# FFN hidden phase: operands, first weights and scratch rows moved into tiles of pools that are already open

A Trainium2 kernel in Tile, reviewed for correctness before it was run.

## The reference

~~~python
import math
import jax, jax.numpy as jnp
from jax import lax
import numpy as np
D_MODEL = 1024
BATCH = 1
SEQ = 1024
DEPTH = 1
CHUNK = 64
Q_BLOCK = 128
HEAD_DIM = 64
N_RET_HEADS = 8
N_FOX_HEADS = 8
RET_WIDTH = N_RET_HEADS * HEAD_DIM
FOX_WIDTH = N_FOX_HEADS * HEAD_DIM
MIX_WIDTH = RET_WIDTH + FOX_WIDTH
N_MEM = 256
N_XATTN_HEADS = 4
XATTN_HEAD_DIM = D_MODEL // N_XATTN_HEADS
D_FF = -(-8 * D_MODEL // (3 * 256)) * 256
ROPE_BASE = 10000.0
EPS = 1e-6
NEG_INF = -1e30
IN_SIZES = (RET_WIDTH, RET_WIDTH, RET_WIDTH, RET_WIDTH, FOX_WIDTH, FOX_WIDTH, FOX_WIDTH, N_FOX_HEADS)
IN_WIDTH = sum(IN_SIZES)
kernel_name = "hymba_retention_fox_hybrid_block"
def _split_points(sizes):
    pts, acc = [], 0
    for s in sizes[:-1]:
        acc += s
        pts.append(acc)
    return pts
def rmsnorm(x, g):
    xf = x.astype(jnp.float32)
    y = xf * lax.rsqrt(jnp.mean(xf * xf, axis=-1, keepdims=True) + EPS)
    return (y * g.astype(jnp.float32)).astype(x.dtype)
def head_group_norm(x, g):
    xf = x.astype(jnp.float32)
    mu = jnp.mean(xf, axis=-1, keepdims=True)
    xc = xf - mu
    var = jnp.mean(xc * xc, axis=-1, keepdims=True)
    return (xc * lax.rsqrt(var + EPS) * g.astype(jnp.float32)).astype(x.dtype)
def rotary(x, pos):
    d = x.shape[-1]
    inv_freq = ROPE_BASE ** (-jnp.arange(0, d, 2, dtype=jnp.float32) / d)
    ang = pos[:, None] * inv_freq[None, :]
    cos = jnp.cos(ang)[:, None, :].astype(x.dtype)
    sin = jnp.sin(ang)[:, None, :].astype(x.dtype)
    x1, x2 = x[..., : d // 2], x[..., d // 2:]
    return jnp.concatenate([x1 * cos - x2 * sin, x1 * sin + x2 * cos], axis=-1)
def chunk_retention(q, k, v):
    B, T, H, d = q.shape
    dv = v.shape[-1]
    nc = T // CHUNK
    dt = q.dtype
    log_g = jnp.log(1.0 - 2.0 ** (-5.0 - jnp.arange(H, dtype=jnp.float32)))
    idx = jnp.arange(CHUNK, dtype=jnp.float32)
    intra_decay = jnp.exp(log_g[:, None, None] * jnp.abs(idx[:, None] - idx[None, :])).astype(dt)
    q_decay = jnp.exp(log_g[None, :] * (idx[:, None] + 1.0)).astype(dt)
    k_decay = jnp.exp(log_g[None, :] * (CHUNK - 1.0 - idx[:, None])).astype(dt)
    chunk_decay = jnp.exp(log_g * CHUNK).astype(dt)[:, None, None]
    qc = (q * (d ** -0.5)).reshape(B, nc, CHUNK, H, d)
    kc = k.reshape(B, nc, CHUNK, H, d)
    vc = v.reshape(B, nc, CHUNK, H, dv)
    scores = jnp.einsum('bnihd,bnjhd->bnhij', qc, kc) * intra_decay
    intra = jnp.einsum('bnhij,bnjhe->bnihe', scores, vc)
    kv = jnp.einsum('bnjhd,bnjhe->nbhde', kc * k_decay[:, :, None], vc)
    def step(state, kv_c):
        return state * chunk_decay + kv_c, state
    _, s_prev = lax.scan(step, jnp.zeros((B, H, d, dv), kv.dtype), kv)
    inter = jnp.einsum('bnihd,nbhde->bnihe', qc * q_decay[:, :, None], s_prev)
    return (intra + inter).reshape(B, T, H, dv)
def forgetting_attention(q, k, v, log_f):
    B, T, H, d = q.shape
    F = jnp.cumsum(log_f, axis=1).transpose(0, 2, 1)
    qh = (q * (d ** -0.5)).transpose(0, 2, 1, 3)
    kh = k.transpose(0, 2, 1, 3)
    vh = v.transpose(0, 2, 1, 3)
    qpos = jnp.arange(Q_BLOCK)
    outs = []
    for blk in range(T // Q_BLOCK):
        q0 = blk * Q_BLOCK
        kend = q0 + Q_BLOCK
        logits = jnp.einsum('bhqd,bhkd->bhqk', qh[:, :, q0:kend], kh[:, :, :kend]).astype(jnp.float32)
        logits = logits + F[:, :, q0:kend, None] - F[:, :, None, :kend]
        causal = (q0 + qpos)[:, None] >= jnp.arange(kend)[None, :]
        logits = jnp.where(causal, logits, NEG_INF)
        p = jax.nn.softmax(logits, axis=-1).astype(v.dtype)
        outs.append(jnp.einsum('bhqk,bhkd->bhqd', p, vh[:, :, :kend]))
    return jnp.concatenate(outs, axis=2).transpose(0, 2, 1, 3)
def memory_cross_attention(hn, mem, w_xq, w_xkv, g_mem, g_xq, g_xk, w_xo):
    B, T, _ = hn.shape
    M = mem.shape[1]
    q = (hn @ w_xq).reshape(B, T, N_XATTN_HEADS, XATTN_HEAD_DIM)
    q = rmsnorm(q, g_xq)
    kv = rmsnorm(mem, g_mem) @ w_xkv
    k, v = jnp.split(kv, 2, axis=-1)
    k = rmsnorm(k.reshape(B, M, N_XATTN_HEADS, XATTN_HEAD_DIM), g_xk)
    v = v.reshape(B, M, N_XATTN_HEADS, XATTN_HEAD_DIM)
    logits = jnp.einsum('bthd,bmhd->bhtm', q, k).astype(jnp.float32) * (XATTN_HEAD_DIM ** -0.5)
    p = jax.nn.softmax(logits, axis=-1).astype(v.dtype)
    o = jnp.einsum('bhtm,bmhd->bthd', p, v).reshape(B, T, D_MODEL)
    return o @ w_xo
def setup_inputs(seed: int = 0) -> dict:
    key = jax.random.key(seed)
    ks = jax.random.split(key, 24)
    f32 = jnp.float32
    D = D_MODEL
    def w(k, shape, fan_in):
        return jax.random.normal(k, shape, f32) * fan_in ** -0.5
    def gain(k, shape):
        return 1.0 + 0.02 * jax.random.normal(k, shape, f32)
    return {
        "x": jax.random.normal(ks[0], (BATCH, SEQ, D), f32),
        "mem": jax.random.normal(ks[1], (BATCH, N_MEM, D), f32),
        "g_mix": gain(ks[2], (DEPTH, D)),
        "w_in": w(ks[3], (DEPTH, D, IN_WIDTH), D),
        "b_forget": jax.random.uniform(ks[4], (DEPTH, N_FOX_HEADS), f32, 1.0, 4.0),
        "g_ret_out": gain(ks[5], (DEPTH, N_RET_HEADS, HEAD_DIM)),
        "g_fox_q": gain(ks[6], (DEPTH, HEAD_DIM)),
        "g_fox_k": gain(ks[7], (DEPTH, HEAD_DIM)),
        "w_out": w(ks[8], (DEPTH, MIX_WIDTH, D), MIX_WIDTH),
        "g_xattn": gain(ks[9], (DEPTH, D)),
        "w_xq": w(ks[10], (DEPTH, D, D), D),
        "w_xkv": w(ks[11], (DEPTH, D, 2 * D), D),
        "g_mem": gain(ks[12], (DEPTH, D)),
        "g_xq": gain(ks[13], (DEPTH, XATTN_HEAD_DIM)),
        "g_xk": gain(ks[14], (DEPTH, XATTN_HEAD_DIM)),
        "w_xo": w(ks[15], (DEPTH, D, D), D),
        "g_ffn": gain(ks[16], (DEPTH, D)),
        "w_gate": w(ks[17], (DEPTH, D, D_FF), D),
        "w_up": w(ks[18], (DEPTH, D, D_FF), D),
        "w_down": w(ks[19], (DEPTH, D_FF, D), D_FF),
    }
def reference(x, mem, g_mix, w_in, b_forget, g_ret_out, g_fox_q, g_fox_k, w_out,
              g_xattn, w_xq, w_xkv, g_mem, g_xq, g_xk, w_xo,
              g_ffn, w_gate, w_up, w_down):
    B, T, _ = x.shape
    pos = jnp.arange(T, dtype=jnp.float32)
    splits = _split_points(IN_SIZES)
    h = x
    for l in range(DEPTH):
        hn = rmsnorm(h, g_mix[l])
        proj = hn @ w_in[l]
        rq, rk, rv, rg, fq, fk, fv, ff = jnp.split(proj, splits, axis=-1)
        rq = rotary(rq.reshape(B, T, N_RET_HEADS, HEAD_DIM), pos)
        rk = rotary(rk.reshape(B, T, N_RET_HEADS, HEAD_DIM), pos)
        ret = chunk_retention(rq, rk, rv.reshape(B, T, N_RET_HEADS, HEAD_DIM))
        ret = head_group_norm(ret, g_ret_out[l]).reshape(B, T, RET_WIDTH)
        ret = jax.nn.silu(rg) * ret
        fq = rmsnorm(fq.reshape(B, T, N_FOX_HEADS, HEAD_DIM), g_fox_q[l])
        fk = rmsnorm(fk.reshape(B, T, N_FOX_HEADS, HEAD_DIM), g_fox_k[l])
        log_f = jax.nn.log_sigmoid(ff.astype(jnp.float32) + b_forget[l].astype(jnp.float32))
        fox = forgetting_attention(fq, fk, fv.reshape(B, T, N_FOX_HEADS, HEAD_DIM), log_f)
        fox = fox.reshape(B, T, FOX_WIDTH)
        h = h + jnp.concatenate([ret, fox], axis=-1) @ w_out[l]
        h = h + memory_cross_attention(rmsnorm(h, g_xattn[l]), mem, w_xq[l], w_xkv[l],
                                       g_mem[l], g_xq[l], g_xk[l], w_xo[l])
        hn = rmsnorm(h, g_ffn[l])
        h = h + (jax.nn.silu(hn @ w_gate[l]) * (hn @ w_up[l])) @ w_down[l]
    return h
_drawn_inputs = setup_inputs
def setup_inputs(seed=0):
    import zlib
    import numpy as np
    out = dict(_drawn_inputs(seed))
    spreads = {}
    factors = {'g_mix': 2.878,
     'g_ret_out': 6.616,
     'g_fox_q': 8.0,
     'g_fox_k': 8.0,
     'g_xattn': 8.0,
     'g_mem': 8.0,
     'g_xq': 8.0,
     'g_xk': 8.0,
     'g_ffn': 11.866}
    for name, (base, spread) in spreads.items():
        noise = np.random.default_rng([zlib.crc32(name.encode()), seed]).standard_normal(out[name].shape)
        drawn = base * np.exp(spread * noise) if base else spread * noise
        out[name] = __import__('jax').numpy.asarray(drawn.astype(out[name].dtype))
    for name, factor in factors.items():
        out[name] = (out[name] * factor).astype(out[name].dtype)
    return out
~~~

## The kernel before

This version deadlocked:

~~~text
DeadlockException: Deadlock detected!
  line 1276, in kernel: nc = build({n: v.shape for n, v in m.items()})
  line 1267, in build: with tile.TileContext(nc) as tc:
~~~

Parts that the change does not touch are left out, as marked.

~~~python
import math
from contextlib import ExitStack
import numpy as np
import concourse.bacc as bacc
import concourse.bass as bass
import concourse.tile as tile
from concourse import mybir
from concourse.bass_utils import run_bass_kernel_spmd
F32 = mybir.dt.float32
F32R = mybir.dt.float32r
AF = mybir.ActivationFunctionType
ALU = mybir.AluOpType
AX = mybir.AxisListType
PSUM = bass.MemoryType.PSUM
DRAM = bass.MemoryType.DRAM
P = 128
D = 1024
T = 1024
NT = T // P
KC = D // P
HD = 64
NP_ = 4
RW = 512
M = 256
NX = 4
XD = 256
FF = 2816
NF_ = FF // P
ROPE_BASE = 10000.0
CHUNK = 64
EPS = 1e-6
BIG = 3.0e38
def shape_constants():
# ... lines 34 to 45 left out
    ang = (np.arange(T, dtype=np.float32)[:, None] * inv[None, :].astype(np.float32)).astype(np.float32)
    cs = np.stack([np.cos(ang.astype(np.float64)), np.sin(ang.astype(np.float64))], 1)
    cs = cs.reshape(NT, P, 2, HD // 2).transpose(1, 0, 2, 3)
    c = lambda a: np.ascontiguousarray(a.astype(np.float32))
    return {
        "c_ident": c(np.eye(P)),
        "c_dmask": c(dmask),
# ... lines 53 to 58 left out
NS = 3
NTP = 2
SLOW = 2.0
SLOW2 = 1.8
SLOW3 = 1.8
HOLD = 1.5
PREP = 3000.0
# ... lines 66 to 68 left out
GATE = 6000.0
SLACK = 1000.0
SMAX = 1750.0
XPREP = 2200.0
CONVT = 6000.0
P_W = -1000
P_TP = 200
P_EXP = -1000
P_ROT = -60
P_GATE = 0
P_FQK = 20
P_XA = 200
P_EV = 0
P_XS = 60
class Driver:
    def __init__(self):
        self.now = 0.0
        self.slow = SLOW
        self.threads = []
        self.slots = {}
    def spawn(self, gen, delay=0.0):
        self.threads.append([self.now + delay, None, gen])
    def _step(self, th):
        try:
            v = next(th[2])
        except StopIteration:
            return False
        if callable(v):
            th[1] = v
        else:
            cost, delay = v
            self.now += cost
            th[0], th[1] = self.now + delay * self.slow, None
        return True
    def _ready(self, th):
        return th[0] <= self.now and (th[1] is None or th[1]())
    def run(self, main):
        line = [self.now, None, main]
        while line is not None or self.threads:
            th = next((t for t in self.threads if self._ready(t)), None)
            if th is not None:
                if not self._step(th):
                    self.threads.remove(th)
            elif line is not None and self._ready(line):
                if not self._step(line):
                    line = None
# ... lines 115 to 122 left out
def trace(tc, a, out):
    nc = tc.nc
    ctx = ExitStack()
    drv = Driver()
    def pool(name, bufs=1, side="left", space=None, stack=None):
# ... lines 128 to 134 left out
        cm = tc.tile_pool(**kw)
        return (stack or ctx).enter_context(cm)
    mm, act, dve, pol, sp = nc.tensor, nc.scalar, nc.vector, nc.gpsimd, nc.sync
    prio = lambda n: tc.high_priority(offset=n)
    f32 = lambda t: t.bitcast(F32)
    TR = 109.0
    flip = lambda o, x: mm.transpose(o, x, ident)
    act.preload_act_table_set("natural_log_exp_and_others")
    NG = NT // 2
    dram = pool("scratch", space=DRAM)
    o_dram = [dram.tile([KC, P, 2 * P], F32, name=f"o_dram{g}") for g in range(NG)]
    o2_dram = [dram.tile([KC, P, 2 * P], F32, name=f"o2_dram{g}") for g in range(NG)]
    f_dram = dram.tile([8, T], F32, name="f_dram")
    GROUPS = [[list(range(f, f + n)), list(range(f + n, f + 2 * n))] for f, n in ((0, 3), (6, 4), (14, 4))]
    a_dram = [[dram.tile([len(fs), P, T], F32, name=f"a_dram{g}_{i}") for i, fs in enumerate(h)] for g, h in enumerate(GROUPS)]
    h_dram = dram.tile([NT, P, D], F32, name="h_dram")
    base = pool("base")
    raws = pool("raws", 3)
    ident = base.tile([P, P], F32, name="ident")
    sm = pool("small", 2)
    ps = pool("ps", 1, space=PSUM)
    ps_mm = lambda: ps.tile([P, 512], F32, name="ps_mm", tag="mm", bufs=2)
    ps_s = lambda: ps.tile([P, 512], F32, name="ps_s", tag="s", bufs=NS)
    ps_tp = lambda: ps.tile([P, 4, P], F32, name="ps_tp", tag="tp", bufs=NTP)
    ps_pv = lambda: ps.tile([P, 512], F32, name="ps_pv", tag="pv", bufs=1)
    take_s = lambda hold: drv.take("s", NS, hold)
    take_tp = lambda hold: drv.take("tp", NTP, hold)
    halves_stack = ExitStack()
    halves = pool("halves", 1, stack=halves_stack)
    half = lambda i, shape, name: halves.tile(shape, F32R, name=name, tag=f"half{i}", bufs=1)
    LW = ExitStack()
    wA = pool("wA", 5, stack=LW)
    big = pool("big", 1, stack=LW)
    more = [None]
    bt = lambda i, shape, name: (big if i < 8 else more[0]).tile(shape, F32R, name=name, tag=f"b{i}", bufs=1)
    W_AT, CONV_AT = (0, 2, 4), (6, 8, 10)
    hn_last = [half(i, [P, 4, 1024], "hn_last") for i in range(2)]
    cvn = [0]
    def conv_pair(shape, names):
        i = CONV_AT[cvn[0] % 3]
        cvn[0] += 1
        return [bt(i + n, shape, name) for n, name in enumerate(names)]
    wcount = [-1]
    def split_w(raw, shape):
        n = wcount[0] % 8 if wcount[0] >= 0 else 7
        if n < 3:
            hi, lo = (bt(W_AT[n] + i, shape, name) for i, name in enumerate(("w_hi", "w_lo")))
        else:
            hi = wA.tile(shape, F32R, name="w_hi", tag="whi")
            lo = wA.tile(shape, F32R, name="w_lo", tag="wlo")
        if wcount[0] >= 0:
            wcount[0] += 1
        with prio(P_W):
            act.copy(hi, raw)
            dve.tensor_tensor(lo, raw, f32(hi), ALU.subtract)
        return hi, lo
    def fetch_rows(src, k2, width, segs):
        raw = raws.tile([P, 2, 520 if width > 512 else 512], F32, name="raw", tag="raw")
        v = src[k2 * 2 * P:(k2 + 1) * 2 * P, :].rearrange("(k p) c -> p k c", p=P)
        off = 0
        for c0, m, pitch, n in segs:
            if m == 1:
                sp.dma_start(raw[:, :, off:off + n], v[:, :, c0:c0 + n])
            else:
                s0 = c0 % pitch
                for k in range(2):
                    pieces = v[:, k, c0 - s0:c0 - s0 + m * pitch].rearrange("p (s c) -> p s c", s=m)[:, :, s0:s0 + n]
# ... lines 202 to 208 left out
    def load_full(src):
        return [load_cols(src, c) for c in range(2)]
    def prod3(o, xh, xl, wh, wl, first, last):
        mm.matmul(o, xh, wh, start=first, stop=False)
        mm.matmul(o, xh, wl, start=False, stop=False)
        mm.matmul(o, xl, wh, start=False, stop=last)
    def gemm(o, x, w, c0, c1):
        xh, xl = x
        for k in range(KC):
# ... lines 218 to 220 left out
    def rstd(ss, n, inv):
        ms = sm.tile([P, 8], F32, name="ms", tag="n_ms", bufs=3)[:, :n]
        y = sm.tile([P, 8], F32, name="y", tag="n_y", bufs=3)[:, :n]
        t = sm.tile([P, 8], F32, name="t", tag="n_t", bufs=3)[:, :n]
        r = sm.tile([P, 8], F32, name="r", tag="n_r", bufs=3)[:, :n]
# ... lines 226 to 242 left out
    def norm(xt, gbc, xs):
        ss = sm.tile([P, 1], F32, name="ss", tag="ss1")
# ... lines 245 to 264 left out
    FX = ExitStack()
    foxp = pool("fox", 1, side="right", stack=FX)
    RT = ExitStack()
    retp = pool("ret", 1, side="right", stack=RT)
    xts, hnT = {}, {}
    def x_load(t):
        xts[t] = foxp.tile([P, T], F32, name="xt", tag="s_sb", bufs=4)
        sp.dma_start(xts[t], a["x"][t * P:(t + 1) * P, :])
    def x_scale(t):
        xs = foxp.tile([P, 2, T], F32, name="xs", tag=("kst", "vst")[t % 2], bufs=1)[:, 0, :]
        norm(xts.pop(t), gmix, xs)
        return xs
    def x_parts(t, xs):
        if t < 4:
            hi, lo = (bt(2 * t + i, [P, KC, P], name) for i, name in enumerate(("hn_hi", "hn_lo")))
# ... lines 280 to 283 left out
    tri = retp.tile([P, P], F32, name="tri")
    gg = foxp.tile([P, 2, T], F32, name="gg", tag="fb", bufs=1)
# ... lines 286 to 294 left out
    dmask = retp.tile([P, 8, P], F32, name="dmask")
    gqt = retp.tile([P, NP_, P], F32, name="gqt")
    kdec = retp.tile([P, 8], F32, name="kdec")
    cdec = retp.tile([P, NP_], F32, name="cdec")
    cs = retp.tile([P, NT, 2, HD // 2], F32, name="cs")
    gret = retp.tile([P, NP_], F32, name="gret")
    state = [retp.tile([P, P], F32, name=f"state{i}") for i in range(2)]
    gqk = base.tile([P, 2], F32, name="gqk")
    bf = retp.tile([P, 8], F32, name="bf")
    ff = retp.tile([P, NT, 8], F32, name="ff")
# ... lines 305 to 320 left out
    RG = 2
    def ret_gate(p, g, ro, rg):
# ... lines 323 to 325 left out
        with prio(P_GATE):
            mu = sm.tile([P, nh], F32, name="mu", tag="mu")
            vs = sm.tile([P, nh], F32, name="vs", tag="vs")
# ... lines 329 to 331 left out
            sq = retp.tile([P, n, P], F32, name="sq", tag="sq", bufs=1)
# ... lines 333 to 346 left out
        ot = retp.tile([P, n, P], F32, name="ret_ot", tag="sq", bufs=1)
# ... lines 348 to 352 left out
    def ret_tile(p, t, v, rot, ro, prev):
# ... lines 354 to 358 left out
        qT = retp.tile([P, P], F32, name="qT", tag="qT", bufs=2)
        kT = retp.tile([P, P], F32, name="kT", tag="kT", bufs=2)
        act.copy(kT, tp[:, 1, :])
        dve.tensor_tensor(qT, tp[:, 0, :], gqt[:, p, :], ALU.mult)
        if t < NT - 1:
            k2 = retp.tile([P, 2, HD], F32, name="k2", tag="k2", bufs=2)
# ... lines 365 to 368 left out
        sm_ = retp.tile([P, 2, P], F32, name="sm_", tag="sm_", bufs=2)
# ... lines 370 to 433 left out
    def ret_main(c, p):
# ... lines 435 to 440 left out
        for t in range(NT):
            if t % RG == 0:
                ro = retp.tile([P, RG, P], F32, name="ro", tag="ro", bufs=2)
                rg = retp.tile([P, RG, P], F32, name="rg", tag="rg", bufs=3)
# ... lines 445 to 463 left out
            v = retp.tile([P, P], F32, name="v", tag="v", bufs=3)
# ... lines 465 to 472 left out
            with prio(P_ROT):
                ra = retp.tile([P, 4, 2, 32], F32, name="ra", tag="ra", bufs=1)
                rb = retp.tile([P, 4, 2, 32], F32, name="rb", tag="rb")
# ... lines 476 to 491 left out
    def forget_cumsum():
        z = ff.rearrange("p t h -> p (t h)")
        azlf = foxp.tile([P, 2, NT * 8], F32, name="azlf", tag="fd", bufs=2)
# ... lines 495 to 501 left out
        frow = foxp.tile([8, T], F32, name="frow", tag="s_sb", bufs=4)
# ... lines 503 to 517 left out
    S_CUTS = {1: [1], 2: [2], 3: [3], 4: [4], 5: [3, 2], 6: [3, 3], 7: [4, 3], 8: [4, 4]}
    tok = {"s_sb": 2, "pv": 1}
    def fox_group(p, g, h, qa, qb, kst, vst, fb):
# ... lines 521 to 523 left out
        for i in range(2):
            qt = 2 * g + i
            n = qt + 1
            s_sb = foxp.tile([P, T], F32, name="s_sb", tag="s_sb", bufs=4)
            fd = foxp.tile([P, P], F32, name="fd", tag="fd", bufs=2)
            pol.affine_select(fd, fb[:, h, qt * P:(qt + 1) * P], [[-1, P]], ALU.is_ge, 1.0e30, base=0, channel_multiplier=1)
            mins = sm.tile([P, 4], F32, name="mins", tag="mins")
# ... lines 531 to 552 left out
            sums = sm.tile([P, 2], F32, name="sums", tag="sums")
# ... lines 554 to 564 left out
        def transposes(jb):
# ... lines 566 to 573 left out
            ph = foxp.tile([P, 4, P], F32R, name="p_hi", tag="p_hi", bufs=2)
            pl = foxp.tile([P, 4, P], F32R, name="p_lo", tag="p_lo", bufs=2)
# ... lines 576 to 596 left out
        ot = foxp.tile([P, 256], F32, name="fox_ot", tag="fox_ot", bufs=2)
# ... lines 598 to 605 left out
    def fox_main(c, p):
# ... lines 607 to 609 left out
        kst = foxp.tile([P, 2, T], F32R, name="kst", tag="kst", bufs=1)
        vst = foxp.tile([P, 2, NT, P], F32R, name="vst", tag="vst", bufs=1)
        fb = foxp.tile([P, 2, T], F32, name="fb", tag="fb", bufs=1)
# ... lines 613 to 626 left out
        def prep(g, dups):
            yield 0.0, PREP
            qa = foxp.tile([P, 2, 2, P], F32R, name="qa", tag="qa", bufs=2)
            qb = foxp.tile([P, 2, 2, P], F32R, name="qb", tag="qb", bufs=2)
# ... lines 631 to 650 left out
        for g in range(NG):
            fqk = foxp.tile([P, 2, 256], F32, name="fqk", tag="fqk", bufs=1)
# ... lines 653 to 668 left out
            with prio(P_FQK):
                ss = sm.tile([P, 8], F32, name="ss8", tag="ss8")
                dups = [foxp.tile([P, 6, HD], F32, name="dup", tag="dup", bufs=2) for _ in range(2)]
# ... lines 672 to 685 left out
    gx = base.tile([P, 2, 2], F32, name="gx")
    gbc = lambda name: st["mx"].tile([P, D], F32, name=name, tag="gbc", bufs=1)
    xs_tile = lambda name: st["mx"].tile([P, D], F32, name=name, tag="xs", bufs=1)
    def conv(src, t):
        ot = raws.tile([P, KC, P], F32, name="of", tag="raw")
# ... lines 691 to 694 left out
        return hi, lo, drv.now + CONVT
    def bring(src, done, need, nxt, past, room=lambda t: True):
        for t in range(NT):
            yield lambda: done[t // 2] == need and past[0] >= t - 2 and room(t)
# ... lines 699 to 724 left out
    def mem_ahead():
# ... lines 726 to 733 left out
        for t in range(2):
            mt = raws.tile([P, D], F32, name="mt", tag="raw")
# ... lines 736 to 743 left out
    def fox_end():
# ... lines 745 to 747 left out
        pairs = [hp.tile([P, 2, D], F32, name=f"h{t}") for t in range(NT // 2)]
# ... lines 749 to 751 left out
    def kv_main():
# ... lines 753 to 776 left out
        for c in range(4):
            w = w_xkv.pop(c)
            for t in range(2):
# ... lines 780 to 791 left out
                else:
                    kk = bt(CONV_AT[0] + t, [P, 2, 2, XD], "kk").bitcast(F32)
                    kn, kq = kk[:, 0], kk[:, 1]
                    ss = sm.tile([P, 2], F32, name="ss2", tag="ss2")
# ... lines 796 to 829 left out
    def xattn_main():
# ... lines 831 to 837 left out
        def q_heads(t, qn):
# ... lines 839 to 841 left out
            qh = xap.tile([P, 2, NX, P], F32R, name="qh", tag="qh", bufs=2)
            ql = xap.tile([P, 2, NX, P], F32R, name="ql", tag="ql", bufs=2)
# ... lines 844 to 853 left out
        def attend():
            for g in range(NG):
                for x2 in range(2):
                    ph = xap.tile([P, 2, 2, 256], F32R, name="xp_hi", tag="xp_hi", bufs=1)
                    pl = xap.tile([P, 2, 2, 256], F32R, name="xp_lo", tag="xp_lo", bufs=1)
                    pts = []
                    for i in range(2):
# ... lines 861 to 872 left out
                        mx = sm.tile([P, 2], F32, name="mx", tag="mx")
                        sums = sm.tile([P, 4], F32, name="xsums", tag="xsums")
                        with prio(P_XA):
                            dve.tensor_reduce(mx, sps.rearrange("p (y m) -> p y m", y=2), AX.X, ALU.max, negate=True)
                            pt = xap.tile([P, 2, M], F32, name="pt", tag="pt", bufs=2)
# ... lines 878 to 883 left out
                    for i in range(2):
# ... lines 885 to 888 left out
                        for y in range(2):
                            for mc in range(2):
                                flip(tp[:, y * 2 + mc, :], pt[:, y, mc * P:(mc + 1) * P])
                        cols = slice(i * P, (i + 1) * P)
                        t4 = tp.rearrange("p (y m) t -> p y m t", y=2)
                        act.copy(ph[:, :, :, cols], t4)
                        dve.tensor_tensor(pl[:, :, :, cols], t4, f32(ph[:, :, :, cols]), ALU.subtract)
                        yield 4 * TR, 0.0
                    yield 0.0, 2000.0
                    for y in range(2):
# ... lines 899 to 910 left out
                        ot = xap.tile([P, 2, 256], F32, name="x_ot", tag="x_ot", bufs=2)
                        act.copy(ot.rearrange("p a b -> p (a b)"), pv)
                        sp.dma_start(o2_dram[g][2 * x:2 * x + 2].rearrange("k p t -> p k t"), ot)
                        o2_done[g] += 1
        drv.spawn(attend())
        xq_past = [0]
        nxt, past = st["nxt_o2"] = {}, [0]
        for t in range(NT):
            if t == NT - 2:
                drv.spawn(bring(o2_dram, o2_done, NX, nxt, past, lambda t: xq_past[0] >= min(NT - 2 + t, NT)))
            yield lambda: t in hn
            x = hn.pop(t)
            qn = raws.tile([P, NX, XD], F32, name="qn", tag="raw")
            qsq = xap.tile([P, XD], F32, name="qsq", tag="qsq", bufs=1)
            ss = sm.tile([P, 4], F32, name="ss4", tag="ss4")
            for c in range(2):
                o = ps_mm()
                yield from gemm(o, x, w[c], 0, 512)
                act.copy(qn[:, 2 * c:2 * c + 2, :].rearrange("p a b -> p (a b)"), o)
                for y in range(2):
                    act.activation(qsq, o[:, y * XD:(y + 1) * XD], AF.Square, accum_out=ss[:, 2 * c + y:2 * c + y + 1])
            with prio(P_XA):
                r = rstd(ss, 4, 1.0 / XD)
                dve.tensor_tensor(qn, qn, r.unsqueeze(2).to_broadcast([P, NX, XD]), ALU.mult)
            drv.spawn(q_heads(t, qn))
            xq_past[0] = t + 1
            if t + 3 < NT:
                drv.spawn(st["x_norm"](t + 3))
            if t == NT - 2:
                st["w_xo"] = load_full(a["w_xo"])
    def xo_main():
        w = st.pop("w_xo")
        h = st["h"]
        gff = gbc("gff")
        bcast(gff, a["g_ffn"])
        f_done = st["f_done"] = [0]
        def f_norm(t):
            yield lambda: f_done[0] >= t - 1
            xs = raws.tile([P, D], F32, name="xs", tag="raw") if t % 2 else xs_tile("xs")
            norm(h[t], gff, xs)
            pol.dma_start(h_dram[t], h[t])
            st["normed"] += 1
            yield 0.0, 4500.0 if t < NT - 1 else 2600.0
            cols = slice((t % 4) * P, (t % 4 + 1) * P)
            yield lambda: "xr" in st and f_done[0] >= t
            for b in range(2):
                yield from take_tp(2200)
                tp = ps_tp()
                for j in range(4):
                    flip(tp[:, j, :], xs[:, (4 * b + j) * P:(4 * b + j + 1) * P])
                with prio(P_TP):
                    act.copy(st["xr"][t // 4][:, 4 * b:4 * b + 4, cols], tp)
                    if t < 4:
                        hi, lo = st["x1"][b][:, :4, cols], st["x1"][b][:, 4:, cols]
                        act.copy(hi, tp)
                        dve.tensor_tensor(lo, tp, f32(hi), ALU.subtract)
                yield 4 * TR, 0.0
            if t >= 4:
                x11, x12, x21, x22 = (st["xr"][i // 2][:, 4 * (i % 2):4 * (i % 2) + 4, cols] for i in range(4))
                s1 = st["h01"][:, :, cols]
                dve.tensor_tensor(s1, x21, x22, ALU.subtract)
                dve.tensor_tensor(x21, x11, x21, ALU.subtract)
                dve.tensor_tensor(x11, s1, x11, ALU.subtract)
                dve.tensor_tensor(x12, x12, x11, ALU.add)
            f_done[0] += 1
            yield 0.0, 2000.0
        def opened():
            yield lambda: all(n == NX for n in o2_done)
            XA.close()
            xrp = pool("xr", 1, side="right", stack=R12)
            st["x1"] = [half(i, [P, 8, 512], "x1") for i in range(2)]
            st["xr"] = [xrp.tile([P, KC, 512], F32, name=f"xr{i}") for i in range(2)]
        st["normed"] = 0
        drv.spawn(opened())
        drv.spawn(first_sums())
        yield from out_proj(*st.pop("nxt_o2"), w, lambda t: None, lambda t: drv.spawn(f_norm(t)), first_gates)
    AHEAD = 3
    def load_gate(f):
        raw = raws.tile([P, KC, P], F32, name="raw", tag="raw")
        sp.dma_start(raw, a["w_gate"][:, f * P:(f + 1) * P].rearrange("(k p) c -> p k c", p=P))
        return split_w(raw, [P, KC, P])
    def first_gates():
        st["gates"] = [load_gate(f) for f in range(AHEAD)]
    def load_blocks(r, f):
        for b, (src, k) in enumerate((("w_gate", 0), ("w_up", 0), ("w_up", 1), ("w_gate", 1))):
            sp.dma_start(r[:, b], a[src][k * 512:(k + 1) * 512, f * P:(f + 1) * P].rearrange("(k p) c -> p k c", p=P))
    def first_sums():
        yield lambda: st["normed"] > 5
        blocks = lambda x: x.rearrange("p (b k c) -> p b k c", b=x.shape[1] // 512, c=P)
        r = blocks(st["pairs"][2].rearrange("p a d -> p (a d)"))
        load_blocks(r, 0)
        t13, t24 = (bt(6 + i, [P, 2, 4, P], "t_first").bitcast(F32) for i in range(2))
        dve.tensor_tensor(t13, r[:, 0:2], r[:, 1:3], ALU.add)
        dve.tensor_tensor(t24[:, 0], t13[:, 0], r[:, 2], ALU.add)
        dve.tensor_tensor(t24[:, 1], t24[:, 0], r[:, 3], ALU.add)
        st["first"] = {"Q5": t13[:, 0], "P6": t24[:, 0], "Q3": r[:, 2], "P7": t13[:, 1], "Q4": t24[:, 1]}
        st["room"] = r[:, 0:2].bitcast(F32R)
    def first_weights():
        w = {}
        for what, x in st["first"].items():
            o = st["room"] if what == "Q4" else bt({"Q3": 8, "P6": 9, "Q5": 10, "P7": 11}[what], [P, 2, 4, P], "w_first")
            w[what] = hi, lo = o[:, 0], o[:, 1]
            act.copy(hi, x)
            dve.tensor_tensor(lo, x, f32(hi), ALU.subtract)
        return w
    def into(q, terms, first):
        n = len(terms)
        for k, (wh, wl, xh, xl) in enumerate(terms):
            mm.matmul(q, wh, xh, start=first and k == 0, stop=False, skip_group_check=True)
            mm.matmul(q, wh, xl, start=False, stop=False, skip_group_check=True)
            mm.matmul(q, wl, xh, start=False, stop=k == n - 1, skip_group_check=True)
            yield 700.0, 0.0
    W1, RR = ExitStack(), ExitStack()
    def hidden_main():
        f_done = st["f_done"]
        x1, xr = st["x1"], st["xr"]
        A = {"P1": (x1[0][:, :4], x1[0][:, 4:]), "P2": (x1[1][:, :4], x1[1][:, 4:])}
        alpha, beta, gamma, p1, s1, u2, q5, at = ({} for _ in range(8))
        pp, wp = [None], [None]
        def row(f):
            if f not in at:
                at[f] = pp[0].tile([P, T], F32, name="at", tag="at")
            return at[f]
        def step(f, what, w):
            xh, xl = A[what]
            terms = [(w[0][:, k], w[1][:, k], xh[:, k], xl[:, k]) for k in range(4)]
            if what == "P1":
                alpha[f] = ps_s()
                yield from into(alpha[f], terms, True)
                ab = raws.tile([P, 2, 512], F32, name="p1", tag="raw") if f < AHEAD else pp[0].tile([P, 2, 512], F32, name="p1", tag="p1")
                p1[f], s1[f] = ab[:, 0, :], ab[:, 1, :]
                act.copy(p1[f], alpha[f])
            elif what == "P2":
                beta[f] = ps_mm()
                yield from into(beta[f], terms, True)
                dve.tensor_tensor(s1[f], beta[f], p1[f], ALU.add)
                if f >= AHEAD:
                    act.activation(s1[f], s1[f], AF.Silu)
            elif what == "Q5":
                gamma[f] = ps_tp().rearrange("p a b -> p (a b)")
                yield from into(gamma[f], terms, True)
                q5[f] = pp[0].tile([P, 512], F32, name="q5", tag="q5")
                act.copy(q5[f], gamma[f])
                if f < AHEAD:
                    act.activation(s1[f], s1[f], AF.Silu)
            elif what == "P6":
                yield from into(alpha[f], terms, False)
                u2[f] = pp[0].tile([P, 512], F32, name="u2", tag="u2")
                act.copy(u2[f], alpha[f])
            elif what == "P7":
                yield from into(alpha[f], terms, False)
                c = row(f)
                dve.tensor_tensor(c[:, 512:], q5.pop(f), alpha[f], ALU.subtract)
            elif what == "Q3":
                yield from into(gamma[f], terms, False)
                c = row(f)
                dve.tensor_tensor(c[:, :512], gamma.pop(f), u2.pop(f), ALU.subtract)
                dve.tensor_tensor(c[:, :512], c[:, :512], s1.pop(f), ALU.mult)
            else:
                yield from into(alpha[f], terms, False)
                s2 = pp[0].tile([P, 512], F32, name="s2", tag="s2")
                act.activation(s2, alpha.pop(f), AF.Silu)
                c = at.pop(f)
                dve.tensor_tensor(c[:, 512:], c[:, 512:], s2, ALU.mult)
                for g, hs in enumerate(GROUPS):
                    for i, fs in enumerate(hs):
                        if f in fs:
                            pol.dma_start(a_dram[g][i][fs.index(f)], c)
        yield lambda: f_done[0] >= 4 and "first" in st
        first_w = first_weights()
        for f in range(AHEAD):
            gh, gl = st["gates"][f]
            yield from step(f, "P1", (gh[:, :4], gl[:, :4]))
            yield from step(f, "P2", (gh[:, 4:], gl[:, 4:]))
        yield lambda: f_done[0] == NT
        LW.close()
        wp[0] = pool("ffn_x", 1, stack=W1)
        xs = {"Q5": st["h01"], "P6": xr[0][:, :4], "Q3": xr[0][:, 4:], "P7": xr[1][:, :4], "Q4": xr[1][:, 4:]}
        for what, x in xs.items():
            A[what] = [wp[0].tile([P, 4, 512], F32R, name=f"x{what}{i}") for i in range(2)]
        def parts(whats, cols):
            for what in whats:
                hi, lo = (y[:, :, cols] for y in A[what])
                act.copy(hi, xs[what][:, :, cols])
                dve.tensor_tensor(lo, xs[what][:, :, cols], f32(hi), ALU.subtract)
        with prio(P_XS):
            parts(("Q5", "P6"), slice(0, 384))
            parts(("Q5", "P6"), slice(384, 512))
            for what in ("Q3", "P7", "Q4"):
                parts((what,), slice(0, 512))
        R12.close()
        HP.close()
        ra = pool("ffn_a", 1, side="right", stack=RR)
        rr = pool("ffn_w", 1, side="right", stack=RR)
        pp[0] = pool("ffn_t", 1, stack=W1)
        seq = []
        for f in range(AHEAD):
            seq += [(f, "P6"), (f, "Q3"), (f, "P7"), (f + 1, "Q5" if f + 1 < AHEAD else "P1"), (f, "Q4")]
        seq.insert(0, (0, "Q5"))
        for f in range(AHEAD, NF_):
            seq += [(f, p) for p in ("P1", "Q5", "P6", "P2", "P7", "Q3", "Q4") if (f, p) not in seq]
        raw, t13, t2 = {}, {}, {}
        def load_w(f):
            raw[f] = ra.tile([P, 4, 4, P], F32, name="raw_w", tag="raw_w", bufs=2)
            load_blocks(raw[f], f)
        def weights_of(f, what):
            if (f, what) in first:
                return first[f, what]
            r = raw[f]
            if what == "Q5":
                t13[f] = ra.tile([P, 2, 4, P], F32, name="t13", tag="t13", bufs=1)
                dve.tensor_tensor(t13[f], r[:, 0:2], r[:, 1:3], ALU.add)
                x = t13[f][:, 0]
            elif what == "P6":
                x = t2[f] = ra.tile([P, 4, P], F32, name="t2", tag="t2", bufs=1)
                dve.tensor_tensor(x, t13[f][:, 0], r[:, 2], ALU.add)
            elif what == "Q4":
                x = ra.tile([P, 4, P], F32, name="t4", tag="t4", bufs=1)
                dve.tensor_tensor(x, t2.pop(f), r[:, 3], ALU.add)
            elif what == "P7":
                x = t13.pop(f)[:, 1]
            else:
                x = r[:, {"P1": 0, "P2": 3, "Q3": 2}[what]]
            hi = rr.tile([P, 4, P], F32R, name="w_hi", tag="wh", bufs=RING)
            lo = rr.tile([P, 4, P], F32R, name="w_lo", tag="wl", bufs=RING)
            act.copy(hi, x)
            dve.tensor_tensor(lo, x, f32(hi), ALU.subtract)
            if what == "Q4" and f + 2 < NF_:
                load_w(f + 2)
            return hi, lo
        first = {(0, what): w for what, w in first_w.items()}
        load_w(1)
        load_w(2)
        made = []
        for n, (f, what) in enumerate(seq):
            while len(made) < min(n + RING - 2, len(seq)):
                made.append(weights_of(*seq[len(made)]))
            yield from step(f, what, made[n])
            made[n] = None
    RING = 10
    def down_main():
        h = {}
        RR.close()
        W1.close()
        halves_stack.close()
        dl = pool("down_l", 1)
        dr = [pool(f"down_r{i}", 1, side="right") for i in range(2)]
        BLOCKS = ("A11", "B11", "A21", "A22", "B12", "B22", "A12", "B21")
        raw = {}
        room = list(range(10))
        def load(g, name):
            fs = GROUPS[g][(int(name[2]) if name[0] == "A" else int(name[1])) - 1]
            half = (int(name[1]) if name[0] == "A" else int(name[2])) - 1
            cols = slice(half * 512, (half + 1) * 512)
            i = room.pop(0)
            x = dr[i // 3 > 0].tile([P, 4, 512], F32, name="raw_d", tag=f"raw_d{i}")[:, :len(fs)]
            if name[0] == "A":
                sp.dma_start(x, a_dram[g][GROUPS[g].index(fs)][:, :, cols].rearrange("g p t -> p g t"))
            else:
                sp.dma_start(x, a["w_down"][fs[0] * P:(fs[-1] + 1) * P, cols].rearrange("(g p) c -> p g c", p=P))
            raw[g, name] = x, i
        def split(x):
            hi, lo = (dl.tile([P, 4, 512], F32R, name=f"op{i}", tag="op", bufs=10)[:, :x.shape[1]] for i in range(2))
            act.copy(hi, x)
            dve.tensor_tensor(lo, x, f32(hi), ALU.subtract)
            return hi, lo
        PRODUCTS = ("P1", "Q5", "P6", "Q3", "P7", "P2", "Q4")
        todo = [(g, x) for g in range(len(GROUPS)) for x in BLOCKS]
        def operands(g, what):
            a11, b11, a21, a22, b12, b22, a12, b21 = (raw[g, x][0] for x in BLOCKS)
            add = lambda o, x, y: dve.tensor_tensor(o, x, y, ALU.add)
            sub = lambda o, x, y: dve.tensor_tensor(o, x, y, ALU.subtract)
            if what == "P1":
                x, y = a11, b11
            elif what == "Q5":
                sub(a11, a11, a21)
                sub(a21, a21, a22)
                add(b11, b11, b12)
                x, y = a21, b11
            elif what == "P6":
                dve.scalar_tensor_tensor(a21, a11, -1.0, a22, ALU.mult, ALU.subtract)
                add(b11, b11, b22)
                x, y = a21, b11
            elif what == "Q3":
                add(a21, a21, a12)
                x, y = a21, b22
            elif what == "P7":
                add(b12, b12, b22)
                x, y = a11, b12
            elif what == "P2":
                x, y = a12, b21
            else:
                add(b11, b11, b21)
                x, y = a22, b11
            made = split(x) + split(y)
            for name in {"Q3": ("A21",), "P7": ("A11", "B12", "B22"), "P2": ("A12",), "Q4": ("B21", "A22", "B11")}.get(what, ()):
                room.append(raw[g, name][1])
            while todo and room and todo[0][0] <= g + 1:
                load(*todo.pop(0))
            return made
        banks = [[ps_s(), ps_s(), ps_s(), ps_pv()], [ps_mm(), ps_mm()] + [ps_tp().rearrange("p a b -> p (a b)") for _ in range(2)]]
        seq = [(g, p) for g in range(len(GROUPS)) for p in PRODUCTS]
        for _ in BLOCKS:
            load(*todo.pop(0))
        made = []
        for n, (g, what) in enumerate(seq):
            while len(made) < min(n + 3, len(seq)):
                made.append(operands(*seq[len(made)]))
            if n == 0:
                for t in range(NT):
                    h[t] = dl.tile([P, D], F32, name=f"hh{t}")
# ... lines 1222 to 1224 left out
            main, other = banks[g % 2], banks[1 - g % 2]
            qs = other if what in ("Q5", "Q3", "P2") else main
            for i in range(4):
                rows = slice(i * P, (i + 1) * P)
                terms = [(ah[:, k, rows], al[:, k, rows], bh[:, k], bl[:, k]) for k in range(ah.shape[1])]
                yield from into(qs[i], terms, what in ("P1", "Q5", "P2"))
                h11, h12, h21, h22 = (h[i + 4 * y][:, z * 512:(z + 1) * 512] for y in range(2) for z in range(2))
                o, op = {"P1": (h11, ALU.add), "Q5": (h22, ALU.add), "P6": (h12, ALU.subtract), "Q3": (h12, ALU.add),
                         "P7": (h22, ALU.subtract), "P2": (h11, ALU.add), "Q4": (h21, ALU.add)}[what]
                dve.tensor_tensor(o, o, qs[i], op)
                if g == len(GROUPS) - 1 and what in ("Q3", "P7", "P2", "Q4"):
                    y, z = {"Q3": (0, 1), "P7": (1, 1), "P2": (0, 0), "Q4": (1, 0)}[what]
                    t = i + 4 * y
                    sp.dma_start(out[t * P:(t + 1) * P, z * 512:(z + 1) * 512], o)
    def mixing():
        for c, (kind, p) in enumerate(order):
            yield from (ret_main if kind == "r" else fox_main)(c, p)
            if c == 0:
                drv.spawn(forget_cumsum())
            if c == len(order) - 2:
                drv.slow = SLOW2
                drv.spawn(kv_ahead())
                drv.spawn(mem_ahead())
                drv.spawn(fox_end())
    def whole():
        yield from mixing()
# ... lines 1251 to 1256 left out
        yield from down_main()
    with tc.manual_schedule(engines={mybir.EngineType.PE}):
        drv.run(whole())
    ctx.close()
NAMES = ["x", "mem", "g_mix", "w_in", "b_forget", "g_ret_out", "g_fox_q", "g_fox_k", "w_out", "g_xattn", "w_xq",
         "w_xkv", "g_mem", "g_xq", "g_xk", "w_xo", "g_ffn", "w_gate", "w_up", "w_down"]
def build(shapes):
    nc = bacc.Bacc("TRN2", target_bir_lowering=False, num_devices=1)
    a = {n: nc.dram_tensor(n, list(s), F32, kind="ExternalInput").ap() for n, s in shapes.items()}
    out = nc.dram_tensor("out", [T, D], F32, kind="ExternalOutput").ap()
    with tile.TileContext(nc) as tc:
        trace(tc, a, out)
    return nc
def arrays(inputs):
    m = {n: np.ascontiguousarray(np.asarray(inputs[n])[0]) for n in NAMES}
# ... lines 1272 to 1279 left out
~~~

## The change

The hidden phase of the FFN should start its second-level products without opening new left-side pools over memory still in use. Split activations go into `wA` slots and `b` slots as the output projection's weights, the first gates and the first weights are finished with. The row, `p1`, `q5`, `u2` and `s2` scratch goes into the `mx` tags and the two `t_first` tiles. Most of the first three operands is split ahead of the last token tile, and `Q5`, `P6` and `Q3` of block 0 run before the right-side pools are replaced.

~~~diff
--- before.py
+++ after.py
@@ -78,9 +78,8 @@
 P_GATE = 0
 P_FQK = 20
 P_XA = 200
 P_EV = 0
-P_XS = 60
 class Driver:
     def __init__(self):
         self.now = 0.0
         self.slow = SLOW
@@ -1003,42 +1002,40 @@
         dve.tensor_tensor(t13, r[:, 0:2], r[:, 1:3], ALU.add)
         dve.tensor_tensor(t24[:, 0], t13[:, 0], r[:, 2], ALU.add)
         dve.tensor_tensor(t24[:, 1], t24[:, 0], r[:, 3], ALU.add)
         st["first"] = {"Q5": t13[:, 0], "P6": t24[:, 0], "Q3": r[:, 2], "P7": t13[:, 1], "Q4": t24[:, 1]}
-        st["room"] = r[:, 0:2].bitcast(F32R)
-    def first_weights():
-        w = {}
-        for what, x in st["first"].items():
-            o = st["room"] if what == "Q4" else bt({"Q3": 8, "P6": 9, "Q5": 10, "P7": 11}[what], [P, 2, 4, P], "w_first")
-            w[what] = hi, lo = o[:, 0], o[:, 1]
-            act.copy(hi, x)
-            dve.tensor_tensor(lo, x, f32(hi), ALU.subtract)
-        return w
+        st["t_room"] = [x.rearrange("p a k c -> p (a k c)") for x in (t13, t24)]
+    def first_weight(what, o):
+        x = st["first"][what]
+        hi, lo = (o[:, i].rearrange("p (k c) -> p k c", c=P) for i in range(2))
+        act.copy(hi, x)
+        dve.tensor_tensor(lo, x, f32(hi), ALU.subtract)
+        return hi, lo
     def into(q, terms, first):
         n = len(terms)
         for k, (wh, wl, xh, xl) in enumerate(terms):
             mm.matmul(q, wh, xh, start=first and k == 0, stop=False, skip_group_check=True)
             mm.matmul(q, wh, xl, start=False, stop=False, skip_group_check=True)
             mm.matmul(q, wl, xh, start=False, stop=k == n - 1, skip_group_check=True)
             yield 700.0, 0.0
-    W1, RR = ExitStack(), ExitStack()
+    RR = ExitStack()
     def hidden_main():
         f_done = st["f_done"]
         x1, xr = st["x1"], st["xr"]
-        A = {"P1": (x1[0][:, :4], x1[0][:, 4:]), "P2": (x1[1][:, :4], x1[1][:, 4:])}
+        both = lambda x: [[x[:, 4 * i + k] for k in range(4)] for i in range(2)]
+        A = {"P1": both(x1[0]), "P2": both(x1[1])}
         alpha, beta, gamma, p1, s1, u2, q5, at = ({} for _ in range(8))
-        pp, wp = [None], [None]
         def row(f):
             if f not in at:
-                at[f] = pp[0].tile([P, T], F32, name="at", tag="at")
+                at[f] = st["mx"].tile([P, T], F32, name="at", tag="xs", bufs=1)
             return at[f]
         def step(f, what, w):
             xh, xl = A[what]
-            terms = [(w[0][:, k], w[1][:, k], xh[:, k], xl[:, k]) for k in range(4)]
+            terms = [(w[0][:, k], w[1][:, k], xh[k], xl[k]) for k in range(4)]
             if what == "P1":
                 alpha[f] = ps_s()
                 yield from into(alpha[f], terms, True)
-                ab = raws.tile([P, 2, 512], F32, name="p1", tag="raw") if f < AHEAD else pp[0].tile([P, 2, 512], F32, name="p1", tag="p1")
+                ab = raws.tile([P, 2, 512], F32, name="p1", tag="raw") if f < AHEAD else st["mx"].tile([P, 2, 512], F32, name="p1", tag="gbc", bufs=1)
                 p1[f], s1[f] = ab[:, 0, :], ab[:, 1, :]
                 act.copy(p1[f], alpha[f])
             elif what == "P2":
                 beta[f] = ps_mm()
@@ -1048,15 +1045,15 @@
                     act.activation(s1[f], s1[f], AF.Silu)
             elif what == "Q5":
                 gamma[f] = ps_tp().rearrange("p a b -> p (a b)")
                 yield from into(gamma[f], terms, True)
-                q5[f] = pp[0].tile([P, 512], F32, name="q5", tag="q5")
+                q5[f] = st["t_room"][0][:, :512]
                 act.copy(q5[f], gamma[f])
                 if f < AHEAD:
                     act.activation(s1[f], s1[f], AF.Silu)
             elif what == "P6":
                 yield from into(alpha[f], terms, False)
-                u2[f] = pp[0].tile([P, 512], F32, name="u2", tag="u2")
+                u2[f] = st["t_room"][0][:, 512:]
                 act.copy(u2[f], alpha[f])
             elif what == "P7":
                 yield from into(alpha[f], terms, False)
                 c = row(f)
@@ -1067,47 +1064,63 @@
                 dve.tensor_tensor(c[:, :512], gamma.pop(f), u2.pop(f), ALU.subtract)
                 dve.tensor_tensor(c[:, :512], c[:, :512], s1.pop(f), ALU.mult)
             else:
                 yield from into(alpha[f], terms, False)
-                s2 = pp[0].tile([P, 512], F32, name="s2", tag="s2")
+                s2 = st["t_room"][1][:, :512]
                 act.activation(s2, alpha.pop(f), AF.Silu)
                 c = at.pop(f)
                 dve.tensor_tensor(c[:, 512:], c[:, 512:], s2, ALU.mult)
                 for g, hs in enumerate(GROUPS):
                     for i, fs in enumerate(hs):
                         if f in fs:
                             pol.dma_start(a_dram[g][i][fs.index(f)], c)
+        xs = {"Q5": st["h01"], "P6": xr[0][:, :4], "Q3": xr[0][:, 4:], "P7": xr[1][:, :4], "Q4": xr[1][:, 4:]}
+        wide = lambda i: bt(i, [P, 2, 512], "x_part")
+        pair = lambda: [wA.tile([P, 2, 512], F32R, name=f"x_{n}", tag=f"w{n}") for n in ("hi", "lo")]
+        def operand(what, a, b):
+            A[what] = [[x[:, k] for x in (a[i], b[i]) for k in range(2)] for i in range(2)]
+            parts_of[what] = a, b
+        def parts(what, c0, c1):
+            for i, (hi, lo) in enumerate(parts_of[what]):
+                x = xs[what][:, 2 * i:2 * i + 2, c0:c1]
+                act.copy(hi[:, :, c0:c1], x)
+                dve.tensor_tensor(lo[:, :, c0:c1], x, f32(hi[:, :, c0:c1]), ALU.subtract)
+        parts_of = {}
+        b_w = lambda i: bt(i, [P, 2, 4, P], "w_first").rearrange("p a k c -> p a (k c)")
         yield lambda: f_done[0] >= 4 and "first" in st
-        first_w = first_weights()
+        first = {(0, what): first_weight(what, b_w(8 + i)) for i, what in enumerate(("Q5", "P6", "Q3"))}
         for f in range(AHEAD):
             gh, gl = st["gates"][f]
             yield from step(f, "P1", (gh[:, :4], gl[:, :4]))
             yield from step(f, "P2", (gh[:, 4:], gl[:, 4:]))
-        yield lambda: f_done[0] == NT
-        LW.close()
-        wp[0] = pool("ffn_x", 1, stack=W1)
-        xs = {"Q5": st["h01"], "P6": xr[0][:, :4], "Q3": xr[0][:, 4:], "P7": xr[1][:, :4], "Q4": xr[1][:, 4:]}
-        for what, x in xs.items():
-            A[what] = [wp[0].tile([P, 4, 512], F32R, name=f"x{what}{i}") for i in range(2)]
-        def parts(whats, cols):
-            for what in whats:
-                hi, lo = (y[:, :, cols] for y in A[what])
-                act.copy(hi, xs[what][:, :, cols])
-                dve.tensor_tensor(lo, xs[what][:, :, cols], f32(hi), ALU.subtract)
-        with prio(P_XS):
-            parts(("Q5", "P6"), slice(0, 384))
-            parts(("Q5", "P6"), slice(384, 512))
-            for what in ("Q3", "P7", "Q4"):
-                parts((what,), slice(0, 512))
+            if f == 0:
+                operand("Q5", pair(), pair())
+                operand("P6", pair(), pair())
+                operand("Q3", pair(), [wide(0), wide(1)])
+                def ahead():
+                    yield lambda: f_done[0] >= NT - 1
+                    for what in ("Q5", "P6", "Q3"):
+                        parts(what, 0, 384)
+                drv.spawn(ahead())
+        yield lambda: f_done[0] == NT and st["normed"] == NT
+        for what in ("Q5", "P6", "Q3"):
+            parts(what, 384, 512)
+        first[0, "P7"] = first_weight("P7", st["mx"].tile([P, 2, 512], F32R, name="w_first", tag="xs", bufs=1))
+        first[0, "Q4"] = first_weight("Q4", st["mx"].tile([P, 2, 512], F32R, name="w_first", tag="gbc", bufs=1))
+        operand("P7", [wide(2), wide(3)], [wide(4), wide(5)])
+        parts("P7", 0, 512)
+        for what in ("Q5", "P6", "Q3"):
+            yield from step(0, what, first[0, what])
+        operand("Q4", [wide(8), wide(9)], [wide(10), wide(11)])
+        parts("Q4", 0, 512)
         R12.close()
         HP.close()
         ra = pool("ffn_a", 1, side="right", stack=RR)
         rr = pool("ffn_w", 1, side="right", stack=RR)
-        pp[0] = pool("ffn_t", 1, stack=W1)
         seq = []
         for f in range(AHEAD):
             seq += [(f, "P6"), (f, "Q3"), (f, "P7"), (f + 1, "Q5" if f + 1 < AHEAD else "P1"), (f, "Q4")]
-        seq.insert(0, (0, "Q5"))
+        seq = seq[2:]
         for f in range(AHEAD, NF_):
             seq += [(f, p) for p in ("P1", "Q5", "P6", "P2", "P7", "Q3", "Q4") if (f, p) not in seq]
         raw, t13, t2 = {}, {}, {}
         def load_w(f):
@@ -1137,9 +1150,8 @@
             dve.tensor_tensor(lo, x, f32(hi), ALU.subtract)
             if what == "Q4" and f + 2 < NF_:
                 load_w(f + 2)
             return hi, lo
-        first = {(0, what): w for what, w in first_w.items()}
         load_w(1)
         load_w(2)
         made = []
         for n, (f, what) in enumerate(seq):
@@ -1150,9 +1162,9 @@
     RING = 10
     def down_main():
         h = {}
         RR.close()
-        W1.close()
+        LW.close()
         halves_stack.close()
         dl = pool("down_l", 1)
         dr = [pool(f"down_r{i}", 1, side="right") for i in range(2)]
         BLOCKS = ("A11", "B11", "A21", "A22", "B12", "B22", "A12", "B21")
~~~

## The check

The check is the build for the chip, then a run in the instruction-level simulator with its race detector on. The run must end, and the outputs must be finite and agree with the reference within bounds. The ways it can end:

A. it passes
B. a data race: two accesses to the same memory (SBUF, PSUM or DRAM) that nothing orders, a PSUM bank conflict among them
C. a semaphore race: a wait that different increments can meet, or an increment or clear that is not ordered with a wait and can change what the wait sees
D. deadlock or hang: instructions wait on each other for ever, whether the build finds the cycle, the simulator stops, or the run times out
E. NaN or inf turns up in an output or on the way
F. wrong values: finite, but they differ from the reference by more than the check allows
G. a read of memory that was never written or still holds another tile's data, or an access out of bounds
H. the build refuses the kernel: no space, an operand or instruction that the hardware rules do not allow, or a check of the builder such as low-precision accumulation
I. the chip stops the program with an error

## The review, before the run

**The old deadlock.** Block 0's `Q4` weights sat in `st["room"]`, inside `pairs[2]`, and were read after `HP.close()`. The `ffn_a`/`ffn_w` pools reuse that memory for `(1, "Q5")`, which precedes `(0, "Q4")` in PE's manual order, so a cycle is plausible. The old `ffn_x`/`ffn_t` pools also covered first weights that were still live. Now nothing in `xr` or `pairs` is read after the closes. Every `parts` and `first_weight` call comes earlier, and the `Q4` weights live in the `gbc` slot.

**wA slots.** `pair()` is called five times, against five `whi` and five `wlo` buffers last held by `w_xo`. `hidden_main` runs after `xo_main`, so every `w_xo` matmul is already traced. Safe.

**b slots.**
- The gates appear to hold b0–b5, since weight pieces come in eights.
- `wide(0)` and `wide(1)` follow P1/P2 of f=0, and `wide(2..5)` follow all gates.
- `wide(8..11)` wait for the block 0 `Q5`, `P6` and `Q3` matmuls. These precede P7 on PE and do not need the Q4 operand.

**t13/t24 (b6, b7) now live to the end of the phase.** A later `conv_pair` on b6 would wait for ever. `bring` issues the last conversion at `past[0] >= 5`, whereas `first_sums` needs `normed > 5`, which is after tile 5's projection. The conversion is therefore traced first.

**Scratch in t13/t24.**
- `q5` overwrites `t13[:,0]` after the Q5 weight split has read it.
- `u2` overwrites `t13[:,1]` after `first_weight("P7", …)`.
- `s2` overwrites `t24[:,0]` after P6's split.
- In `seq`, P7(f) reads `q5` before Q5(f+1) writes it, and Q3(f) reads `u2` before P6(f+1) writes it.

**Least trusted place: tag `xs`, one buffer.**
- It holds block 0's P7 weights when `step(0,"Q3")` calls `row(0)` on the same tag. The DVE write of `c` must wait for P7(0)'s matmuls, which are traced later.
- P7(0) needs only its weights, its operand and the `u2` copy out of `alpha[0]`. It does not need `c` or `gamma[0]`, and it is next on PE after Q3(0).
- `gamma[0]` keeps one of the two `tp` banks meanwhile, Q5(1) takes the other, and Q5(2) comes after the release. No cycle.
- Later rows wait for the previous row's `a_dram` DMA, which follows Q4(f-1). Also safe.

**Tag `gbc`.** The sequence is `gff`, then the Q4 weights, then `p1[3]`. P1(3) follows Q4(0), and later `p1` tiles wait only for Q3(f-1).

**raws, three slots.** `p1[0..2]` live until their Q3, so `f_norm(7)` must claim its slot before `p1[2]`. It needs `f_done >= 6`. Projection tiles take about 11 µs each, so it should claim at spawn, well before P1(2) ends at about 14 µs into the phase.

**Right-side space.** `ffn_a` takes 16+4+2+2 = 24 KiB and `ffn_w` takes 40 KiB. The 64 KiB total equals the 32 KiB of `pairs` plus the 32 KiB of `xr` that they replace. The left side gains no tag and no larger tile. The total is about 206 KiB, and the Trainium skill's SBUF page gives about 208 KiB usable. It is tight, but the same total was already in use beside `xr`.

**Indices.** `operand` builds four k-slices as two from `a` and two from `b`, and `parts` reads `2*i:2*i+2`, which agrees. Columns 0–384 are split after tiles 4–6 and 384–512 after tile 7. `ahead()` runs before the main line because threads are stepped first. `seq[2:]` drops exactly (0,P6) and (0,Q3), and (0,Q5) is no longer inserted.

**PSUM and numerics.** PE order and start flags match the earlier sequence, and the arithmetic is unchanged. Pointwise ordering is tracked by Tile.

**Residual doubt.** The stacks of `mx` and `more` are not shown. They must outlive `HP.close()`, and their use while FX is still open suggests left-side pools under `LW`. An unseen slot cycle is the main remaining risk.

Chances: A 66%, B 3%, C 1%, D 17%, E 1%, F 4%, G 3%, H 4%, I 1%.

Forecast: A

## The result

The version passed the check. It also gave the right result on a Trainium2 chip.

## Why

**The earlier deadlock.** The message names no cycle, so the cause is inferred. In the old `seq`, `(1, "Q5")` stands directly before `(0, "Q4")`, and PE is scheduled by hand. The holder is the later one: Q4(0) reads `st["room"]`, which lies in `pairs[2]`. The waiter is the earlier one: Q5(1) needs weights made from `raw_w` and `t13`, in `ffn_a`, opened after `HP.close()`. If one of those tiles lay over `pairs[2]`, Q5(1) waited for Q4(0) while Q4(0) stood behind it on PE.

The new code removes that dependence. Every `parts` and `first_weight` call comes before `R12.close()`, and Q4(0)'s weights sit in tag `gbc`. The old `ffn_x` and `ffn_t` pools, opened after `LW.close()` while first weights were still to be read, left in the same edit. The runs therefore do not say which part cured it.

**Tag `xs`, one buffer.** It holds P7(0)'s weights when Q3(0) asks for `row(0)`. The DVE write of the row waits for P7(0), which is next on PE. P7(0)'s matmuls need their weights, their operand and the `u2` copy out of `alpha[0]`, but not the row, which is written after them. Had those matmuls needed the row, or stood behind something that did, the two would have waited on each other.

**Scratch in `t13` and `t24`.** `q5`, `u2` and `s2` are views, not new tiles, so code order alone decides what each read finds.
- `u2` overwrites `t13[:, 1]`, the source of P7's first weights. `first_weight("P7", ...)` stands before `step(0, "P6")`. Swapped, the weights would have been made from `u2`, giving finite wrong values.
- `s2` takes `t24[:, 0]`, P6's source, and leaves Q4's source alone.
- In the traced order, P7(0) reads `q5` before Q5(1) rewrites it, and Q3(0), now traced ahead of `seq`, reads `u2` before P6(1) does.

**wA slots.** `pair()` is called five times against `pool("wA", 5, stack=LW)`. These operands are read until the last blocks. A sixth call would have waited for a Q5 operand whose last reader comes after the sixth tile's own first reader, which is a cycle.

**b8 to b11.** The first weights of Q5, P6 and Q3 sit in b8 to b10. Their matmuls are traced before `operand("Q4", ...)` reuses the slots, and they need nothing of Q4's operand.

**Tag `gbc`.** P1(3) comes after Q4(0) in `seq`, so `p1[3]` waits only for work already ahead on PE.

**Split columns.** `ahead()` waits for `f_done[0] >= NT - 1`. The tiles finish in order, so tiles 0 to 6 are done and columns 0 to 384 are complete. With `NT - 2`, tile 6's columns could have been taken too early. `Driver.run` steps ready threads before the main line, so `ahead()` has been traced by the time Q5(0) reads the operand.

**The three `raws` slots.** `p1[0..2]` can fill all three until Q3(0), which needs tile 7. `f_norm(7)` must therefore claim its slot before `p1[2]`. The edit adds no cost to the driver's clock up to that point, so the claim order should be the same in both versions. The passing build then suggests it was not the earlier cycle.

**Not settled.** The placement of `HP` and `mx` and the exact memory total rest on lines left out. None of the slips above was run.

## On a chip

The chip gave the right result, so little is left open here; in general a simulator pass does not fix the PSUM state a kernel inherits, which by the Trainium skill's PSUM page stays in place, within one runtime process, from whatever ran on that core before. In the hidden phase this is covered by the code, because P1, P2 and Q5, the first products into `alpha`, `beta` and `gamma`, pass `first` as `True` to `start=first and k == 0`. Whether one good chip run covers every timing is not shown.

## The review in hindsight

The forecast of A was right. The deciding step was the work on tag `xs`: "P7(0) needs only its weights, its operand and the `u2` copy out of `alpha[0]`. It does not need `c` or `gamma[0]`, and it is next on PE after Q3(0)." That follows the waiter to the holder's last reader, using the fixed PE order. The checks of `t_room` against the first weights, and of five `pair()` calls against five buffers, closed two other likely failures.

Two steps are weaker than they read. The `raws` order was argued from "about 11 µs" per projection tile, a figure the printed lines do not fully support. The review could have noted that the edit leaves the driver's clock there unchanged, although that alone would not have proved it safe, since the earlier version deadlocked. "About 206 KiB" likewise rests on pools that are not printed. The review named the old `room` in `pairs[2]` as a plausible cycle, and the pass agrees with that without proving it.

## What to carry to other kernels

When one engine's order is fixed by hand, take each reused slot, find the last reader of the old tile, and check that neither that reader nor anything ahead of it in the fixed order needs the new tile, directly or through another engine. When a pool is closed and another opened over its memory, list every read of the old tiles that is still to be traced. Where scratch is a view of an old tile instead of a new one, check in code order that each source is read before it is overwritten, since a slip there can give wrong values without a deadlock.
